# A change to a kernel

A Trainium2 kernel in raw Bass. Each change is traced through the code before it is run; then its result is given, and at the end why.

## The inputs

From the reference program:

~~~python
D_MODEL = 1024
BATCH = 1
SEQ = 512
DEPTH = 2
DEC_BATCH = 8
DEC_SEQ = 1
PAST_LEN = 256
PAGE_SIZE = 128
N_EVEN = (DEPTH + 1) // 2
N_ODD = DEPTH // 2
H_A = 4
DK_A = 64
DV_A = 2 * DK_A
Q_BLOCK = 128
H_B = 4
DK_B = 64
DV_B = 128
MLSTM_CHUNK = 128
GATE_CAP = 15.0
D_RNN = 1280
N_BLK = 5
BW = D_RNN // N_BLK
CONV_W = 4
LRU_C = 8.0
D_FF = -(-8 * D_MODEL // (3 * 256)) * 256
ALPHA = (2.0 * DEPTH) ** 0.25
BETA = (8.0 * DEPTH) ** -0.25
ALIBI_SLOPES = np.array([2.0 ** (-8.0 * (h + 1) / H_A) for h in range(H_A)], np.float32)
EVEN_SIZES = [H_A * 2 * DK_A, H_A * 2 * DK_A, H_A * DV_A, H_B * DK_B, H_B * DK_B, H_B * DV_B, H_B * DV_B, H_B, H_B]
EVEN_SPLITS = np.cumsum(EVEN_SIZES)[:-1].tolist()
P_EVEN = sum(EVEN_SIZES)
D_MIX_EVEN = H_A * DV_A + H_B * DV_B
kernel_name = "hybrid_diffattn_mlstm_rglru_decoder_step"
~~~

The reference program's inputs, by name, type and shape:

~~~text
x_prompt: float32 [1, 512, 1024]
x_sample: float32 [8, 1, 1024]
cache_k: float32 [1, 20, 128, 4, 2, 64]
cache_v: float32 [1, 20, 128, 4, 128]
state_C: float32 [1, 8, 4, 128, 64]
state_n: float32 [1, 8, 4, 64]
state_m: float32 [1, 8, 4]
state_h: float32 [1, 8, 1280]
state_conv: float32 [1, 8, 3, 1280]
page_table: int32 [8, 2]
c_prompt: float32 [1, 1024]
c_sample: float32 [8, 1024]
w_ada: float32 [2, 1024, 6144]
b_ada: float32 [2, 6144]
ln_g: float32 [2, 2, 1024]
ln_b: float32 [2, 2, 1024]
w_in_even: float32 [1, 1024, 3080]
w_out_even: float32 [1, 1024, 1024]
lam: float32 [1, 4, 64]
attn_norm_g: float32 [1, 128]
mlstm_norm_g: float32 [1, 4, 128]
b_i: float32 [1, 4]
b_f: float32 [1, 4]
w_in_odd: float32 [1, 1024, 2560]
w_out_odd: float32 [1, 1280, 1024]
conv_w: float32 [1, 4, 1280]
conv_b: float32 [1, 1280]
w_a: float32 [1, 5, 256, 256]
b_a: float32 [1, 1280]
w_x: float32 [1, 5, 256, 256]
b_x: float32 [1, 1280]
lru_lambda: float32 [1, 1280]
w_ffn_in: float32 [2, 1024, 5632]
w_ffn_out: float32 [2, 2816, 1024]
~~~

## The kernel

This version passes the check below. Parts that the changes do not touch are left out, as marked.

~~~python
from contextlib import ExitStack
import math
import numpy as np
import concourse.bass as bass
from concourse import mybir
F32 = mybir.dt.float32
F32R = mybir.dt.float32r
I32 = mybir.dt.int32
ACT = mybir.ActivationFunctionType
ALU = mybir.AluOpType
AX = mybir.AxisListType
P = 128
D = 1024
KD = D // P
SEQ = 512
NS = 8
HALF = 256
HS = NS // 2
HT = HALF + HS
H = 4
DK = 64
DV = 128
# ... lines 23 to 33 left out
BIG = 1e30
# ... lines 35 to 47 stand in the diff
    c[:, C_ID:C_ID + P] = np.eye(P)
# ... lines 49 to 58 left out
    c[:, C_DROW:C_DROW + 256] = (256 - np.arange(256))[None, :]
# ... lines 60 to 65 stand in the diff
    for b in range(8):
        for h in range(H):
# ... lines 68 to 73 left out
def plan():
    st, use, order = {}, {}, []
    def one(*keys):
        for key in keys:
            use[key] = one.g
            one.g += 1
    one.g = 0
    def stage(name, n, k, m, uses):
        s = Stage(name, n, k, m, uses)
        s.c0, s.g0 = stage.c, one.g
# ... lines 84 to 87 left out
        st[name] = s
# ... lines 89 to 93 left out
    for d in range(FIRST):
        one(("mod", d))
        if d >= 1:
            one(("sel", d - 1))
    one(("sel", FIRST - 1))
    stage("ein", 12, 8, 256, 2)
# ... lines 100 to 108 stand in the diff
        one(("bkv", i))
    one("acol", "gs", ("bc", 0), ("S", 0), ("qb", 0), ("qb", 1))
    for s in range(STEPS):
# ... lines 112 to 121 left out
        if d < NBLK:
            one(("mod", d))
        if s < 15:
# ... lines 125 to 131 stand in the diff
        if s == 6:
# ... lines 133 to 135 left out
        if s == 7:
# ... lines 137 to 146 stand in the diff
    for t in range(8):
        one(("rb", t))
    stage("eout", 4, 8, 256, 2)
    one(("ln", 0, 0), ("ln", 0, 1))
    def ffn(l):
        for hf in range(2):
# ... lines 153 to 157 left out
        st[name] = Stage(name, 5, k, 256, uses)
        st[name].chunks, st[name].groups = [], []
# ... lines 160 to 167 left out
        st[name].c0, st[name].g0 = st[name].chunks[0], st[name].groups[0][0]
# ... lines 169 to 174 left out
def trunk(nc, a, o):
    st, use, order = plan()
# ... lines 177 to 201 left out
    with ExitStack() as ctx:
        def sb(name, shape, dt=F32):
            return ctx.enter_context(nc.sbuf_tensor(name, shape, dt))
        def sem(name):
            return ctx.enter_context(nc.semaphore(name))
# ... lines 207 to 212 left out
        cn = sb("cn", [P, C_END])
# ... lines 214 to 228 left out
        sml = sb("sml", [P, 64])
# ... lines 230 to 234 left out
        ident = cn[:, C_ID:C_ID + P]
# ... lines 236 to 240 left out
        smp = nc.alloc_sbuf_tensor_at("smp", [P, 20, NS], F32, offset=base)
# ... lines 242 to 262 left out
        def am(name, shape, off, dt=F32):
            n = 4
            for x in shape[1:]:
                n *= x
            assert base + O_M + off + n <= 229368, name
            return at(name, shape, O_M + off, dt)
        vtok = am("vtok", [P, 4, 512], 0)
        bkv = am("bkv", [P, 4, 768], 8192)
        ktok = am("ktok", [P, 4, 512], 20480)
# ... lines 272 to 276 left out
        rowc = am("rowc", [P, 2, SEQ], 30720)
# ... lines 278 to 282 left out
        R = am("R", [P, 136], 35968)
# ... lines 284 to 290 left out
        sm8 = am("sm8", [P, 96], 38944)
# ... lines 292 to 294 left out
        cgain = am("cgain", [P, 32], 40096)
        rows = am("rows", [P, 6, 2, HT], 40448)
        cmd = am("cmd", [P, 4, P], 40448)
# ... lines 298 to 303 stand in the diff
        Sb = [at(f"Sb{i}", [P, 2, 512], 8 * HTB + i * 4096) for i in range(2)]
        cm = at("cm", [P, 512], 19 * HTB)
        pvrow = [at(f"pvrow{i}", [P, 512], (5 + i) * HTB) for i in range(2)]
        def slot(name, shape, i, off):
            return nc.alloc_sbuf_tensor_at(name, shape, F32, offset=split_at + 4 * (SLOT * i + off))
        WH0, WH1, WL0, WL1 = 0, 1, NSPLIT, NSPLIT + 1
        sqA = [slot("sqA0", [P, 512], WH0, 0), am("sqA1", [P, 512], 57216)]
        Pq, Sc = slot("Pq", [P, 257], WH0, 512), slot("Sc", [P, NPG, 64], WH0, 776)
        np8, ctmp = slot("np8", [P, 512], WH0, 904), slot("ctmp", [P, 256], WH0, 1416)
        Cs = slot("Cs", [P, NS, 256], WH1, 0)
        page = [slot(f"page{i}", [P, NPG, 512], WL0, i * 1024) for i in range(2)]
        stok = slot("stok", [P, 2048], WL1, 0)
        outer_k = [slot(f"outer_k{i}", [P, 512], WL1, i * 512) for i in range(2)]
        MH, ML = at("MH", [P, 8, 2, HT], O_U, F32R), at("ML", [P, 8, 2, HT], O_U + 8 * HTB, F32R)
        mxb = [at(f"mxb{i}", [P, 2, HT], (8 + i) * HTB) for i in range(2)]
        wbh = nc.alloc_sbuf_tensor_at("wbh", [P, 1408], F32R, offset=CN0 + C_MASK * 4)
        wbl = at("wbl", [P, 1408], O_L + 7 * HTB + 2048, F32R)
        wr = [[at(f"wr{i}{j}", [P, SLOT], off, F32R) for j, off in enumerate(offs)]
              for i, offs in enumerate(((25088, 33280), (4160, 12480)))]
# ... lines 323 to 346 left out
        freed = [sem(f"psum_freed{i}") for i in range(NGRP)]
# ... lines 348 to 362 left out
        h_ready, hhi_ready, hlo_ready = sem("h_ready"), sem("hhi_ready"), sem("hlo_ready")
# ... lines 364 to 370 stand in the diff
        kw_ready, pb_ready, smax_ready, w_ready = sem("kw_ready"), sem("p_ready"), sem("smax_ready"), sem("w_ready")
# ... lines 372 to 376 left out
        s_out, rss_ready, sq_rows, root_ready, r_ready = sem("sample_out"), sem("rss_ready"), sem("sq_rows"), sem("root_ready"), sem("r_ready")
# ... lines 378 to 387 left out
        def ps(g):
            return psum[g % NGRP]
# ... lines 390 to 413 left out
        def wait_filled(eng, g):
            eng.wait_ge(filled, g + 1)
        def free(ins, g):
            ins.then_inc(freed[g % NGRP], 1)
        def chain(eng, s):
            n = [0]
            def link(ins):
                n[0] += 1
                ins.then_inc(s, 1)
                eng.wait_ge(s, n[0])
            return link
        landed = {}
        def settled(eng, s, n=1):
            landed[s] = landed.get(s, 0) + n
            eng.wait_ge(s, landed[s])
# ... lines 429 to 456 left out
        def raw_free(sp, gc, it=None):
# ... lines 458 to 461 left out
            if is_ada(old):
# ... lines 463 to 466 left out
                else:
                    wait_filled(sp, use[("mod", d)])
# ... lines 469 to 471 left out
        def _(sp):
            def load(s, c, it=None):
                gc = s.chunks[c]
                slot = gc % NRAW
                raw_free(sp, gc, it)
                v = weight_view(s)
                if s.name[:2] == "fi":
                    src = v[bass.ds(c + it * NRAW, 1)].rearrange("a p k g m -> (a p) k g m") if it is not None else v[c]
                    dst = raw[slot][:].rearrange("p (k g m) -> p k g m", k=8, g=2)
                    for g in range(2):
                        sp.dma_start(dst[:, :, g], src[:, :, g]).then_inc(raw_loaded[slot], 16)
                else:
# ... lines 484 to 486 left out
                    sp.dma_start(dst[:, 0:kh], src[:, 0:kh]).then_inc(raw_loaded[slot], 16)
                    sp.dma_start(dst[:, kh:], src[:, kh:]).then_inc(raw_loaded[slot], 16)
            sp.dma_start(cn[:, 0:C_MASK], a["consts"][:, 0:C_MASK]).then_inc(consts_loaded, 16)
            sp.dma_start(xtok[:], a["x_prompt"][0].rearrange("(b p) d -> p b d", p=P)).then_inc(x_loaded, 16)
            for s in order:
# ... lines 492 to 512 left out
                turn = s.c0 > 0 and is_ada(s.c0 - 1) != is_ada(s.c0)
# ... lines 514 to 526 left out
                if s.c0 == 0:
                    sp.dma_start(cn[:, C_MASK:], a["consts"][:, C_MASK:]).then_inc(tables_loaded, 16)
# ... lines 529 to 545 left out
        def _(pool):
# ... lines 547 to 581 left out
            def load_page(i, what, b):
                for g in range(NPG):
                    pg = pool.value_load(pgt[0:1, 2 * b + g:2 * b + g + 1], min_val=0, max_val=NPOOL - 1)
                    src = a[what][0][bass.ds(pg, 1)]
                    src = src.rearrange("a p h j d -> (a p) (h j d)" if what == "cache_k" else "a p h d -> (a p) (h d)")
# ... lines 587 to 592 stand in the diff
            settled(pool, d_cleared)
# ... lines 594 to 601 left out
            for tb in range(4):
                g = use[("kv", tb)]
                pool.wait_ge(freed[g % NGRP], g // NGRP + 1)
                pool.dma_start(o["k_prompt"][0, 0, tb].rearrange("t h j d -> t (h j d)"), ktok[:, tb]).then_inc(kv_stored, 16)
# ... lines 606 to 608 left out
            for h in range(H):
                pool.dma_start(expm[32 * h + 1:32 * h + 8:2], rowc[h:h + 1, 1].rearrange("e (i q) -> e i q", i=4)).then_inc(m_spread, 16)
            pool.wait_ge(stok_ready, 2)
            pool.dma_start(o["k_sample"][0].rearrange("b t h j d -> (b t) (h j d)"), stok[0:NS, 512:1024]).then_inc(tokens_stored, 16)
            pool.dma_start(o["v_sample"][0].rearrange("b t h d -> (b t) (h d)"), stok[0:NS, 1024:1536]).then_inc(tokens_stored, 16)
            def masked_max(h):
# ... lines 615 to 618 left out
                pool.tensor_tensor(cmd[:], cm[:].rearrange("p (i q) -> p i q", i=4),
                                   cn[:, C_MASK:C_MASK + P].unsqueeze(1).broadcast_to([P, 4, P]), ALU.add).then_inc(cmd_ready, 1)
# ... lines 621 to 627 left out
            for s_ in range(STEPS):
# ... lines 629 to 634 left out
                if s_ == 7:
# ... lines 636 to 639 left out
                    pool.dma_start(o["m_sample"][0], sm8[0:NS, 0:4]).then_inc(sample_stored, 16)
                    pool.dma_start(o["n_sample"][0].rearrange("b h k -> b (h k)"), np8[0:NS, 256:512]).then_inc(sample_stored, 16)
                if s_ == 8:
                    pool.wait_ge(cgain_ready, 1)
                    C4 = Cs[:].rearrange("p b (h k) -> p b h k", h=H)
                    for b in range(NS):
                        ins = pool.tensor_tensor(C4[:, b], C4[:, b], cgain[:, 4 * b:4 * b + 4].unsqueeze(2).broadcast_to([P, H, DK]),
# ... lines 647 to 656 stand in the diff
                                   Cs[:].rearrange("p b (h k) -> p (b h) k", h=H)).then_inc(sample_stored, 16)
# ... lines 658 to 663 left out
            pool.wait_ge(tokens_stored, 32)
            pool.wait_ge(sample_stored, 48)
            pool.wait_ge(kv_stored, 64)
# ... lines 667 to 763 left out
        def middle_act(act, link, hi):
            act.wait_ge(tables_loaded, 16)
            act.wait_ge(evac, 24)
# ... lines 767 to 790 stand in the diff
                free(nc.scalar.activation(bkv[:, tb], ps(g)[:].rearrange("p a b -> p (a b)")[:, 0:768], ACT.Identity), g)
# ... lines 792 to 799 left out
            def decay(k):
# ... lines 801 to 808 left out
                nc.scalar.activation(Ex[quarter][:, 0:P], cmd[:, quarter], ACT.Exp, scale=-1.0, bias=bias).then_inc(ex_ready, 1)
# ... lines 810 to 842 left out
            def head_out(h):
# ... lines 844 to 848 left out
                nc.scalar.activation(sqM[:], num, ACT.Square).then_inc(sqm_ready, 1)
# ... lines 850 to 856 stand in the diff
                act.wait_ge(freed[g % NGRP], g // NGRP + 1)
# ... lines 858 to 862 left out
            def past_row(p):
                g = use[("pv8", p)]
                wait_filled(act, g)
                if p >= 2:
# ... lines 867 to 873 stand in the diff
            head_rows(0)
            act.wait_ge(kv_stored, 64)
# ... lines 876 to 878 left out
            for s_ in range(STEPS):
# ... lines 880 to 884 left out
                if s_ == 4:
                    act.wait_ge(dve_q, 5)
                    nc.scalar.activation(sm8[0:NS, 16:24], sm8[0:NS, 16:24], ACT.Exp).then_inc(act_q, 1)
# ... lines 888 to 895 stand in the diff
                    outputs(s_ - 2)
                if s_ == 8:
                    act.wait_ge(dve_q, 6)
                    nc.scalar.activation(Pq[0:64], Pq[0:64], ACT.Exp, bias=t32[0:64, 0, 0:1],
                                         accum_out=t32[0:64, 0, 1:2]).then_inc(act_q, 1)
# ... lines 901 to 907 left out
# ... lines 908 to 913 stand in the diff
                    for hf in range(2):
                        ins = nc.scalar.activation(rsS[:, 4:8, hf * HS:(hf + 1) * HS], proj[:, 16:20, hf, HALF:HT], ACT.Square)
# ... lines 916 to 924 stand in the diff
            settled(act, root_ready)
            act.wait_ge(stored, 16 * count["middle"])
            for t in range(8):
                g = use[("rb", t)]
                act.wait_ge(freed[g % NGRP], g // NGRP + 1)
                nc.scalar.activation(MH[:, t], mxb[t % 2][:], ACT.Identity).then_inc(mix_hi, 1)
                settled(act, mix_hi)
        @block.scalar
        def _(act):
            link = chain(act, act_step)
            def hi(c):
                if c >= n_chunks or is_ada(c):
                    return
                s = chunk_stage[c]
                act.wait_ge(raw_loaded[c % NRAW], 32 * (c // NRAW + 1))
                where = place.get(c)
                if where == "r0":
                    act.wait_ge(mix_lo, 8)
                elif where in ("u0", "bg", "u1"):
                    before = st["oing"] if s.name == "oout" else st["fi" + s.name[2:]]
                    wait_filled(act, chunk_last_use(before.chunks[-1]))
                if in_u(c):
                    for src, high, _ in u_pieces(c, int(where[1])):
                        ins = nc.scalar.activation(high, src, ACT.Identity)
                    ins.then_inc(hi_done, 1)
                    settled(act, hi_done)
                    return
                if where is not None:
                    f = chunk_floats(c)
                    nc.scalar.activation(flat(c)[0][:, 0:f], raw[c % NRAW][:, 0:f], ACT.Identity).then_inc(hi_done, 1)
                    settled(act, hi_done)
                    return
                w = pair_index[c]
                if w >= NSPLIT:
                    wait_filled(act, chunk_last_use(pair_chunks[w - NSPLIT]))
                if s.name == "gate":
                    src = raw[c % NRAW][:, 0:64].rearrange("p (k g m) -> p k g m", k=8, g=2)
                    dst = whi[w % 2][:, 0:1024].rearrange("p (k g m) -> p k g m", k=8, m=32)[:, :, 0:2, 0:4]
                    ins = nc.scalar.activation(dst, src, ACT.Identity)
                else:
                    f = chunk_floats(c)
                    ins = nc.scalar.activation(whi[w % 2][:, 0:f], raw[c % NRAW][:, 0:f], ACT.Identity)
                ins.then_inc(hi_done, 1)
                settled(act, hi_done)
# ... lines 969 to 981 left out
            def split_u0():
                for t in range(KD):
# ... lines 984 to 988 left out
                    nc.scalar.activation(UH[:, t], ub[t % 2][:], ACT.Identity).then_inc(uhi_ready, 1)
# ... lines 990 to 1002 left out
            def ln_mean(r, hf):
                g = use[("ln", r, hf)]
                act.wait_ge(sums_filled, 2 * r + hf + 1)
                nc.scalar.activation(mu[:, hf], ps(g)[:, 0, 0:HT], ACT.Identity).then_inc(mu_ready, 1)
# ... lines 1007 to 1013 left out
            def high_sample(r, hf):
                act.wait_ge(us_ready, 2 * r + hf + 1)
                nc.scalar.activation(UH[:, :, hf, HALF:HT], us[:, hf], ACT.Identity).then_inc(us_hi, 1)
# ... lines 1017 to 1065 left out
            def outputs():
# ... lines 1067 to 1077 left out
                nc.scalar.activation(ysamp[0:NS, 512:1024], ps(g)[0:NS, 1], ACT.Identity).then_inc(y_act, 1)
                settled(act, y_act)
            def ffn(l):
                for hf in range(2):
                    s = st[f"fi{l}{hf}"]
                    for c in range(s.n):
# ... lines 1084 to 1098 left out
                        nc.scalar.activation(HH[:, c], hb[c % 2][:], ACT.Identity).then_inc(hhi_ready, 1)
# ... lines 1100 to 1110 left out
            nc.scalar.activation(sp8[:, 1], sp8[:, 1], ACT.Exp, scale=-1.0).then_inc(act_q, 1)
            settled(act, act_q)
            act.wait_ge(dve_q, 2)
            nc.scalar.activation(lamr[0:1, 258:260], lamr[0:1, 256:258], ACT.Exp).then_inc(act_q, 1)
            settled(act, act_q)
            act.wait_ge(act_q, 2)
            nc.scalar.activation(sp8[:, 1], sp8[:, 1], ACT.Ln, bias=1.0).then_inc(act_q, 1)
# ... lines 1118 to 1132 left out
            def high_xc(t):
                act.wait_ge(cv_ready, t + 1)
                nc.scalar.activation(XH[:, t], xc[:, t], ACT.Identity).then_inc(xch, 1)
# ... lines 1136 to 1171 left out
            def high_y(t):
                act.wait_ge(y_ready, t + 1)
                nc.scalar.activation(YH[:, t], xc[:, t], ACT.Identity).then_inc(yhi_ready, 1)
# ... lines 1175 to 1261 left out
        def middle_dve(dve, link, lo, block_rows, block_select, scale_and_shift, gate_plus_one):
            v = nc.vector
            dve.wait_ge(tables_loaded, 16)
            v.tensor_copy(smp[:, 0:20].rearrange("p t (a b) -> p t a b", a=2), proj[:, 0:20, :, HALF:HT]).then_inc(smp_ready, 1)
            settled(dve, smp_ready)
            v.tensor_scalar(sml[0:4, 8:9], bgi[0:4, 0:1], 1.0 / 15.0, None, ALU.mult).then_inc(dve_q, 1)
# ... lines 1268 to 1272 left out
            link(v.tensor_scalar(rows[0:4, 2], x_f, -1.0, None, ALU.mult))
            v.tensor_tensor(rows[0:4, 2], rows[0:4, 2], x_f, ALU.max).then_inc(dve_q, 1)
# ... lines 1275 to 1289 stand in the diff
                                          ALU.mult, ALU.max))
            link(v.tensor_tensor(rowc[0:4, 1].rearrange("p (a b) -> p a b", a=2), tok(rows[0:4, 3]),
                                 rowc[0:4, 0].rearrange("p (a b) -> p a b", a=2), ALU.add))
            link(v.tensor_copy(rows[0:4, 5, 0, 0:8].rearrange("p (a b) -> p a b", a=2), smpl(rows[0:4, 0])))
            v.tensor_copy(rows[0:4, 5, 0, 8:16].rearrange("p (a b) -> p a b", a=2), smpl(x_f)).then_inc(rows_ready, 1)
            settled(dve, rows_ready)
            for d in range(FIRST, FIRST + EARLY):
# ... lines 1297 to 1302 stand in the diff
                free(v.tensor_copy(stok[0:NS, i * 1024:(i + 1) * 1024], ps(g)[0:NS].rearrange("p a b -> p (a b)")), g)
                dve.wait_ge(freed[g % NGRP], g // NGRP + 1)
                v.memset(sml[:, 10:11], 0.0).then_inc(stok_ready, 1)
# ... lines 1306 to 1349 left out
            def state_keys(h):
# ... lines 1351 to 1353 left out
                v.tensor_tensor(kw[:], bkv[:, :, 512 + h * DK:512 + (h + 1) * DK],
                                wl[:].unsqueeze(2).broadcast_to([P, 4, DK]), ALU.mult).then_inc(kw_ready, 1)
                settled(dve, kw_ready)
            def past_products(b):
# ... lines 1358 to 1361 left out
                v.tensor_tensor(K, K, ps(g)[:, 0:1, :].broadcast_to([P, NPG, 512]), ALU.mult).then_inc(prod_ready, 1)
# ... lines 1363 to 1373 left out
            sel8 = cn[0:NS, C_SEL:C_SEL + 1024].rearrange("p (b m) -> p b m", b=8)
            q_, k_ = stok[0:NS, 1536:1792], stok[0:NS, 1792:2048]
            w8, g8 = sm8[0:NS, 16:20], sm8[0:NS, 20:24]
# ... lines 1377 to 1382 stand in the diff
                    link(v.tensor_reduce(sm8[0:NS, 40 + 4 * i:44 + 4 * i], np8[0:NS, 256:512].rearrange("p (r d) -> p r d", d=DK),
# ... lines 1384 to 1386 left out
                v.scalar_tensor_tensor(Comb[0:64], cn[0:64, C_COMB + 32:C_COMB + 64], neglam[0:64, 0:1],
                                       cn[0:64, C_COMB:C_COMB + 32], ALU.mult, ALU.add).then_inc(comb_ready, 1)
                settled(dve, comb_ready)
            def sample_gates():
# ... lines 1391 to 1394 left out
                v.tensor_tensor(sm8[0:NS, 20:24], sm8[0:NS, 4:8], sm8[0:NS, 0:4], ALU.subtract).then_inc(dve_q, 1)
# ... lines 1396 to 1401 left out
            def pack_states():
                dve.wait_ge(act_q, 9)
# ... lines 1404 to 1413 left out
                v.tensor_tensor(pack[:, 12:16], g8, sm8[0:NS, 56:60], ALU.mult).then_inc(pack_ready, 1)
# ... lines 1415 to 1419 left out
            def spread_pack():
# ... lines 1421 to 1424 left out
                v.tensor_copy(cgain[:].rearrange("p (b h) -> p b h", h=H), pks[:, :, 0:4]).then_inc(cgain_ready, 1)
# ... lines 1426 to 1442 left out
            def state_values():
                g = use["mv"]
                wait_filled(dve, g)
                dve.wait_ge(tokens_stored, 32)
                free(v.tensor_copy(stok[0:NS, 1024:1536], ps(g)[0:NS, 0]), g)
                dve.wait_ge(freed[g % NGRP], g // NGRP + 1)
            def past_probabilities():
                dve.wait_ge(act_q, 10)
# ... lines 1451 to 1461 left out
            def past_out(p):
                g = use[("turn", p)]
                wait_filled(dve, g)
                c0 = HALF + 2 * (p % 2)
                free(v.tensor_tensor(proj[:, 0:4, p // 2, c0:c0 + 2], ps(g)[:, 0, 0:8].rearrange("p (h e) -> p h e", h=H),
                                     t32[:, 0].rearrange("p (h b) -> p h b", h=H)[:, :, 2 * p:2 * p + 2], ALU.add), g)
                dve.wait_ge(freed[g % NGRP], g // NGRP + 1)
# ... lines 1469 to 1477 left out
            def state_sums(p):
# ... lines 1479 to 1489 left out
                v.memset(sml[:, 10:11], 0.0).then_inc(c_new, 1)
                settled(dve, c_new)
            for s_ in range(STEPS):
# ... lines 1493 to 1506 left out
                if s_ == 10:
                    past_weights()
# ... lines 1509 to 1516 stand in the diff
                    weights(s_ - 1)
                if s_ < 16:
                    decayed(s_)
                    if quarter == 3:
# ... lines 1521 to 1527 stand in the diff
                if s_ == 0:
# ... lines 1529 to 1539 left out
                if s_ == 9:
# ... lines 1541 to 1547 stand in the diff
                        if hf == 0:
# ... lines 1549 to 1560 stand in the diff
            link(v.tensor_tensor(x, x, proj[:, 20:24, :, HALF:HT], ALU.mult))
            dve.wait_ge(den_ready, H)
            dve.wait_ge(expm_ready, 1)
            link(v.tensor_tensor(Dn[:], Dn[:], expm[:], ALU.max))
            link(v.scalar_tensor_tensor(Dn[:], Dn[:], EPS, Dn[:], ALU.mult, ALU.mult))
# ... lines 1566 to 1571 stand in the diff
            for hh in range(H):
                rr = slice(32 * hh, 32 * hh + 8)
                ins = v.tensor_scalar(R[rr, P:P + 8], ps(g)[rr, 1, 0:8], EPS, None, ALU.add)
            free(ins, g)
# ... lines 1576 to 1584 stand in the diff
                dve.wait_ge(mix_hi, t + 1)
                v.tensor_tensor(ML[:, t], mxb[t % 2][:], MH[:, t].bitcast(F32), ALU.subtract).then_inc(mix_lo, 1)
                settled(dve, mix_lo)
            for t in range(8):
# ... lines 1589 to 1595 left out
                dve.wait_ge(freed[g % NGRP], g // NGRP + 1)
# ... lines 1597 to 1602 stand in the diff
            v = nc.vector
            def lo(c):
                if c >= n_chunks or is_ada(c):
                    return
                s = chunk_stage[c]
                w = split_index[c]
                dve.wait_ge(hi_done, w + 1)
                if in_u(c):
                    for src, high, low in u_pieces(c, int(place[c][1])):
                        ins = v.tensor_tensor(low, src, high.bitcast(F32), ALU.subtract)
                    ins.then_inc(lo_done, 1)
                    dve.wait_ge(lo_done, w + 1)
                    return
                if s.name == "gate":
                    src = raw[c % NRAW][:, 0:64].rearrange("p (k g m) -> p k g m", k=8, g=2)
                    vh = flat(c)[0][:, 0:1024].rearrange("p (k g m) -> p k g m", k=8, m=32)[:, :, 0:2, 0:4]
                    vl = flat(c)[1][:, 0:1024].rearrange("p (k g m) -> p k g m", k=8, m=32)[:, :, 0:2, 0:4]
                    ins = v.tensor_tensor(vl, src, vh.bitcast(F32), ALU.subtract)
                else:
                    f = chunk_floats(c)
                    wh, wl_ = flat(c)
                    ins = v.tensor_tensor(wl_[:, 0:f], raw[c % NRAW][:, 0:f], wh[:, 0:f].bitcast(F32), ALU.subtract)
                ins.then_inc(lo_done, 1)
                dve.wait_ge(lo_done, w + 1)
# ... lines 1627 to 1652 left out
            def decay_and_lambda():
# ... lines 1654 to 1664 left out
                dve.wait_ge(act_q, 3)
# ... lines 1666 to 1676 left out
            def block_select(d):
                g = use[("sel", d)]
                wait_filled(dve, g)
                l, r0 = d // 12, 4 * (d % 12)
                b = bT[:, l * 48 + r0:l * 48 + r0 + 4].unsqueeze(2).broadcast_to([P, 4, 9])
                free(v.tensor_tensor(modT[l][:, r0:r0 + 4], ps(g)[:, 0, 0:36].rearrange("p (r c) -> p r c", c=9), b, ALU.add), g)
                dve.wait_ge(freed[g % NGRP], g // NGRP + 1)
# ... lines 1684 to 1686 left out
            def gate_plus_one(l, j):
                gt = part(2 * l + j, 2)
                link(v.tensor_scalar(gt, gt, 1.0, None, ALU.add))
            def scale_and_shift(q):
                r = q - 1
                link(v.tensor_scalar(G9[:, q], part(q, 1), 1.0, None, ALU.add))
                if r < 0:
                    link(v.tensor_copy(B9[:, q], part(q, 0)))
                else:
                    lb = lnT[:, :, 4 + r:5 + r].broadcast_to([P, KD, 9])
                    lg = lnT[:, :, r:r + 1].broadcast_to([P, KD, 9])
                    link(v.tensor_tensor(B9[:, q], G9[:, q], lb, ALU.mult))
                    link(v.tensor_tensor(B9[:, q], B9[:, q], part(q, 0), ALU.add))
                    link(v.tensor_tensor(G9[:, q], G9[:, q], lg, ALU.mult))
# ... lines 1701 to 1769 left out
            def ln_rstd(r, hf):
                dve.wait_ge(sd_ready, 2 * r + hf + 1)
                v.reciprocal(rstd[:, hf], tv[:, hf]).then_inc(rstd_ready, 1)
# ... lines 1773 to 1869 left out
            for c in range(s.n):
                for m in range(2):
                    t, g = 2 * c + m, s.g0 + 2 * c + m
                    wait_filled(dve, g)
                    scale = 0.125 if t < 4 or 12 <= t < 14 else 1.0
# ... lines 1875 to 1877 left out
                v.memset(sml[:, 5:6], 0.0).then_inc(evac, 2)
# ... lines 1879 to 1989 left out
            for i, key in enumerate(("osA", "osB")):
# ... lines 1991 to 1997 left out
                v.memset(sml[:, 7:8], 0.0).then_inc(out_ready, 1)
# ... lines 1999 to 2016 left out
        def middle_pe(pe, begin, done, block_products, block_turn):
# ... lines 2018 to 2021 left out
# ... lines 2022 to 2036 stand in the diff
# ... lines 2037 to 2057 left out
            T.transpose(ps(g)[0:NS, 0, 0:4], rows[0:4, 5, 0, 0:8], ident[0:4, 0:4])
            done(T.transpose(ps(g)[0:NS, 0, 4:8], rows[0:4, 5, 0, 8:16], ident[0:4, 0:4]))
# ... lines 2060 to 2066 stand in the diff
                begin(g)
# ... lines 2068 to 2116 left out
            def pv(u):
# ... lines 2118 to 2122 left out
                for kb in range(i + 1):
                    ins = T.matmul(ps(g)[:, 0, 0:P], vtok[:, kb, h * DV:(h + 1) * DV], wTb[u % 2][:, kb * P:(kb + 1) * P],
                                   start=(kb == 0), stop=(kb == i))
                done(ins)
# ... lines 2127 to 2142 stand in the diff
                g = use["st"]
# ... lines 2144 to 2162 left out
            def past_values(p):
                g = use[("pv8", p)]
                begin(g)
                pe.wait_ge(wts_ready, 1)
                for e in range(2):
                    pe.wait_ge(past_loaded[e], 32 * (4 + p + 1))
                    for pg in range(NPG):
                        j = 32 * (2 * e + pg)
                        ins = T.matmul(ps(g)[j:j + 32, 0], wTs[:, pg], page[e][:, pg], start=True, stop=True)
                done(ins)
            def past_turn(p):
                g = use[("turn", p)]
                begin(g)
                gv = use[("pv8", p)]
                pe.wait_ge(freed[gv % NGRP], gv // NGRP + 1)
                for h in range(H):
                    ins = T.matmul(ps(g)[:, 0, 2 * h:2 * h + 2], pvrow[p % 2][:, h * DV:(h + 1) * DV],
                                   cn[:, C_PV + 8 * p + 2 * h:C_PV + 8 * p + 2 * h + 2], start=True, stop=True)
                done(ins)
            def outer(p):
                g = use[("oc", p)]
                begin(g)
# ... lines 2185 to 2191 stand in the diff
                begin(g)
# ... lines 2193 to 2212 left out
            for s_ in range(STEPS):
# ... lines 2214 to 2223 left out
                if d < NBLK:
                    block_products(d)
                if s_ < 15:
# ... lines 2227 to 2233 stand in the diff
                if s_ == 6:
# ... lines 2235 to 2239 left out
                    state_values()
# ... lines 2241 to 2250 stand in the diff
            pe.wait_ge(r_ready, 1)
            for t in range(8):
# ... lines 2253 to 2266 stand in the diff
            T = nc.tensor
# ... lines 2268 to 2270 left out
            def done(ins, n=1):
                ins.then_inc(filled, n)
# ... lines 2273 to 2420 left out
            def block_products(d):
                g = use[("mod", d)]
                begin(g)
                s = st["ada0" if d < FIRST else "adaB"]
                for e in range(2):
                    gc = s.c0 + 2 * (d - (0 if d < FIRST else FIRST)) + e
                    pe.wait_ge(raw_loaded[gc % NRAW], 32 * (gc // NRAW + 1))
                    for k in range(4):
                        for j in range(4):
                            w0 = k * 512 + j * P
                            ins = T.matmul(ps(g)[32 * j:32 * j + 32, 0, 0:P], cF[:, 4 * e + k], raw[gc % NRAW][:, w0:w0 + P],
                                           start=(e == 0 and k == 0), stop=(e == 1 and k == 3))
                    if e == 0:
                        ins.then_inc(half_done, 1)
                done(ins)
# ... lines 2436 to 2488 left out
            def turn(hf, k0, k1, first=False):
# ... lines 2490 to 2523 left out
    arrays, ins = {}, {}
# ... lines 2525 to 2527 left out
        ins[name] = nc.dram_tensor(f"in_{name}", arr.shape, mybir.dt.from_np(arr.dtype), kind="ExternalInput").ap()
# ... lines 2529 to 2532 left out
~~~

## The check

Each version is built for the chip and then run in the instruction-level simulator with its race detector on. The run must end, and the outputs must be finite and agree with the reference within bounds. A version can fail by a data race, a semaphore race, a deadlock, NaN or inf, wrong values, a read of memory that it has not written, or a refusal by the build. The simulator fills memory that was never written with NaN and refuses most reads of bytes that still belong to an earlier tile.

## Change 1, to the kernel above

~~~diff
--- before.py
+++ after.py
@@ -35,13 +35,14 @@
 EPS = 1e-5
 NRAW, NSPLIT, NGRP = 4, 2, 4
 SLOT = 2048
-STEPS, NBLK, FIRST, EARLY = 18, 24, 4, 4
+STEPS, NBLK, FIRST, EARLY = 18, 24, 4, 3
+PAST_AT, TURN_AT = {10: 0, 12: 1, 13: 2, 15: 3}, {11: 0, 13: 1, 14: 2, 16: 3}
 MIX = [("oinx", 0), ("oinx", 1), ("oinx", 2), ("wax", 0), ("oinx", 3), ("wax", 1), ("oinx", 4), ("wax", 2), ("oing", 0),
        ("oing", 1), ("wax", 3), ("wax", 4), ("oing", 2), ("oing", 3), ("oing", 4)]
 NEARLY = 6
 C_ID, C_ADA, C_MASK, C_DIST, C_SEL, C_COMB, C_SLOPE, C_DROW = 0, 128, 168, 296, 808, 1832, 1896, 1897
-C_SELV, C_ONE, C_PV = 2154, 2218, 2282
-C_END = 2314
+C_SELV, C_ONE, C_PV, C_HEAD = 2154, 2218, 2282, 2314
+C_END = 2318
 def constants():
     c = np.zeros((P, C_END), np.float32)
     i = np.arange(P)
@@ -60,6 +61,8 @@
     for r in range(9):
         for j in range(4):
             c[32 * j + r, C_ADA + 9 * j + r] = 1.0
+    for h in range(H):
+        c[32 * h:32 * h + 32, C_HEAD + h] = 1.0
     for t in range(8):
         c[:, C_SELV + 8 * t + t] = 1.0 / DV
         c[:, C_ONE + 8 * t + t] = 1.0
@@ -100,9 +103,11 @@
     stage("gate", 1, 8, 128, 1)
     one("lam")
     stage("adaB", 2 * (NBLK - FIRST), 4, 512, 0)
-    for i in range(EARLY):
-        one(("kv", i), ("mod", FIRST + i))
-        if i >= 1:
+    for i in range(4):
+        one(("kv", i))
+        if i < EARLY:
+            one(("mod", FIRST + i))
+        if 1 <= i <= EARLY:
             one(("sel", FIRST + i - 1))
     one("stokA", "stokB")
     for i in range(4):
@@ -125,7 +130,7 @@
             one(("S", s + 1))
         if 1 <= s < 17:
             one(("T", s - 1))
-        if d <= NBLK:
+        if s >= 1 and d <= NBLK:
             one(("sel", d - 1))
         if s < 6:
             one(("qb", s + 2))
@@ -137,10 +142,10 @@
             one("st", "mv")
         if s == 9:
             one("wT", ("oc", 0))
-        if 11 <= s <= 14:
-            one(("turn", s - 11))
-        if 10 <= s <= 13:
-            one(("pv8", s - 10))
+        if s in TURN_AT:
+            one(("turn", TURN_AT[s]))
+        if s in PAST_AT:
+            one(("pv8", PAST_AT[s]))
         if s == 12:
             one(("oc", 1))
     one(("rms", 3))
@@ -298,6 +303,7 @@
         sqM = am("sqM", [P, 512], 42496)
         Wb = [am(f"Wb{i}", [P, 512], 44960 + i * 2048) for i in range(2)]
         wTb = [am(f"wTb{i}", [P, 512], 49056 + i * 2048) for i in range(2)]
+        R4 = am("R4", [P, H, 136], 44960)
         CN = am("CN", [P, H, P], 53152)
         st8 = [am(f"st8{i}", [P, 8], 55200 + i * 32) for i in range(2)]
         modrow = am("modrow", [P, 2, P], 56192)
@@ -364,7 +370,7 @@
         evac = sem("proj_evacuated")
         act_q, dve_q = sem("act_answer"), sem("dve_ask")
         lam_ready, smp_ready, rows_ready, stok_ready = sem("lam_ready"), sem("smp_ready"), sem("rows_ready"), sem("stok_ready")
-        kv_stored, tokens_stored, sample_stored = sem("kv_stored"), sem("tokens_stored"), sem("sample_stored")
+        kv_stored, zeroed, tokens_stored, sample_stored = sem("kv_stored"), sem("zeroed"), sem("tokens_stored"), sem("sample_stored")
         past_loaded = [sem(f"past_loaded{i}") for i in range(2)]
         state_loaded, state_n_loaded, m_spread, d_cleared = (sem(n) for n in ("state_loaded", "state_n_loaded", "m_spread", "d_cleared"))
         cmd_ready, ex_ready, wl_ready = sem("cmd_ready"), sem("ex_ready"), sem("wl_ready")
@@ -587,6 +593,8 @@
                     pool.dma_start(page[i][:, g], src).then_inc(past_loaded[i], 16)
             pool.memset(R[:], 1.0).then_inc(d_cleared, 1)
             settled(pool, d_cleared)
+            pool.memset(sm8[:], 0.0).then_inc(d_cleared, 1)
+            settled(pool, d_cleared)
             pool.memset(Dn[:], 0.0).then_inc(d_cleared, 1)
             settled(pool, d_cleared)
             pool.memset(expm[:], 0.0).then_inc(d_cleared, 1)
@@ -647,10 +655,11 @@
                                                  ALU.mult)
                     ins.then_inc(c_scaled, 1)
                     settled(pool, c_scaled)
-                if 11 <= s_ <= 13:
-                    wait_filled(pool, use[("pv8", s_ - 11)])
+                if s_ in (11, 13, 14):
+                    p = TURN_AT[s_]
+                    wait_filled(pool, use[("pv8", p)])
                     for e in range(2):
-                        load_page(e, "cache_v", 2 * (s_ - 10) + e)
+                        load_page(e, "cache_v", 2 * (p + 1) + e)
                 if s_ == 14:
                     pool.wait_ge(c_new, 2)
                     pool.dma_start(o["C_sample"][0].rearrange("b h v k -> v (b h) k"),
@@ -767,24 +776,33 @@
             nc.scalar.activation(proj[:, 20:24], proj[:, 20:24], ACT.Sigmoid).then_inc(act_q, 1)
             settled(act, act_q)
             act.wait_ge(act_q, 4)
+            def token_rows(tb):
+                g = use[("kv", tb)]
+                wait_filled(act, g)
+                link(nc.scalar.activation(ktok[:, tb], ps(g)[:, 0], ACT.Identity))
+                free(nc.scalar.activation(vtok[:, tb], ps(g)[:, 1], ACT.Identity), g)
+                act.wait_ge(freed[g % NGRP], g // NGRP + 1)
             g = use_gate
             wait_filled(act, g)
             act.wait_ge(dve_q, 3)
             nc.scalar.activation(rows[0:4, 0], ps(g)[0:4, :, 0:HT], ACT.Tanh, scale=1.0 / 15.0,
                                  bias=sml[0:4, 8:9]).then_inc(act_q, 1)
             settled(act, act_q)
+            zeros = cn[:, C_DIST:C_DIST + 512]
+            nc.scalar.activation(rowc[:, 0], zeros, ACT.Copy, scale=0.0).then_inc(zeroed, 1)
+            settled(act, zeroed)
+            token_rows(0)
             act.wait_ge(dve_q, 4)
             nc.scalar.activation(rows[0:4, 2], rows[0:4, 2], ACT.Exp, scale=-1.0).then_inc(act_q, 1)
             settled(act, act_q)
             act.wait_ge(act_q, 6)
             nc.scalar.activation(rows[0:4, 2], rows[0:4, 2], ACT.Ln, bias=1.0).then_inc(act_q, 1)
             settled(act, act_q)
-            for tb in range(4):
-                g = use[("kv", tb)]
-                wait_filled(act, g)
-                link(nc.scalar.activation(ktok[:, tb], ps(g)[:, 0], ACT.Identity))
-                free(nc.scalar.activation(vtok[:, tb], ps(g)[:, 1], ACT.Identity), g)
-                act.wait_ge(freed[g % NGRP], g // NGRP + 1)
+            nc.scalar.activation(stok[:, 0:1536].rearrange("p (a b) -> p a b", a=3), zeros.unsqueeze(1).broadcast_to([P, 3, 512]),
+                                 ACT.Copy, scale=0.0).then_inc(zeroed, 1)
+            settled(act, zeroed)
+            for tb in range(1, 4):
+                token_rows(tb)
             for tb in range(4):
                 g = use[("bkv", tb)]
                 wait_filled(act, g)
@@ -850,7 +868,7 @@
                 settled(act, sqm_ready)
                 nc.scalar.activation(tok(proj[:, 16 + h]), num.rearrange("p (a b) -> p a b", a=2), ACT.Identity).then_inc(num_ready, 1)
                 settled(act, num_ready)
-                act.wait_ge(d_cleared, 2)
+                act.wait_ge(d_cleared, 3)
                 nc.scalar.activation(Dn[32 * h:32 * h + 8], ps(g)[32 * h:32 * h + 8, 1, 0:P], ACT.Abs).then_inc(den_ready, 1)
                 settled(act, den_ready)
                 free(nc.scalar.activation(CN[:, h], ps(g)[:, 1, P:2 * P], ACT.Identity), g)
@@ -867,7 +885,7 @@
                     wait_filled(act, use[("turn", p - 2)])
                 free(nc.scalar.activation(pvrow[p % 2][:], ps(g)[:, 0], ACT.Identity), g)
                 act.wait_ge(freed[g % NGRP], g // NGRP + 1)
-            act.wait_ge(d_cleared, 3)
+            act.wait_ge(d_cleared, 4)
             act.wait_ge(m_spread, 64)
             nc.scalar.activation(expm[:], expm[:], ACT.Exp, scale=-1.0).then_inc(expm_ready, 1)
             settled(act, expm_ready)
@@ -888,8 +906,8 @@
                     settled(act, act_q)
                     nc.scalar.activation(sm8[0:NS, 24:28], sm8[0:NS, 0:4], ACT.Exp, scale=-1.0).then_inc(act_q, 1)
                     settled(act, act_q)
-                if 11 <= s_ <= 14:
-                    past_row(s_ - 11)
+                if s_ in TURN_AT:
+                    past_row(TURN_AT[s_])
                 if s_ in (7, 11, 15):
                     square_rows((s_ - 7) // 4)
                 if s_ >= 2:
@@ -908,6 +926,10 @@
                 if s_ < 16 and quarter == 0:
                     state_weights(h)
                 if s_ == 16:
+                    act.wait_ge(tokens_stored, 32)
+                    act.wait_ge(sample_stored, 48)
+                    hi(st["eout"].c0)
+                if s_ == 17:
                     act.wait_ge(s_out, 1)
                     for hf in range(2):
                         nc.scalar.activation(rsS[:, 0:4, hf * HS:(hf + 1) * HS], proj[:, 0:4, hf, HALF:HT], ACT.Square)
@@ -916,9 +938,6 @@
                     ins.then_inc(rss_ready, 1)
                     settled(act, rss_ready)
                     link(nc.scalar.activation(sml[:, 12:13], epsc[:], ACT.Sqrt))
-                    act.wait_ge(tokens_stored, 32)
-                    act.wait_ge(sample_stored, 48)
-                    hi(st["eout"].c0)
             hi(st["eout"].c0 + 1)
             act.wait_ge(sq_rows, 1)
             nc.scalar.activation(R[:], R[:], ACT.Sqrt).then_inc(root_ready, 1)
@@ -1275,15 +1294,18 @@
             settled(dve, dve_q)
             dve.wait_ge(dve_q, 4)
             link(v.tensor_scalar(x_f, x_f, 0.0, None, ALU.min))
+            dve.wait_ge(act_q, 5)
+            free(v.tensor_copy(sml[0:1, 11:12], ps(g)[0:1, 0, 0:1]), g)
+            dve.wait_ge(freed[g % NGRP], g // NGRP + 1)
+            link(v.tensor_scalar(rows[0:4, 0], rows[0:4, 0], 15.0, None, ALU.mult))
             dve.wait_ge(act_q, 7)
-            free(v.tensor_scalar(rows[0:4, 0], rows[0:4, 0], 15.0, None, ALU.mult), g)
-            dve.wait_ge(freed[g % NGRP], g // NGRP + 1)
             link(v.tensor_tensor(x_f, x_f, rows[0:4, 2], ALU.subtract))
             one_row = ones[0:4, 0:1].broadcast_to([4, HALF])
             for hf in range(2):
                 ini = 0.0 if hf == 0 else rows[0:4, 3, 0, HALF - 1:HALF]
                 link(v.tensor_tensor_scan(rows[0:4, 3, hf, 0:HALF], one_row, x_f[:, hf, 0:HALF], ini, ALU.mult, ALU.add))
             link(v.tensor_tensor(tok(rows[0:4, 4]), tok(rows[0:4, 0]), tok(rows[0:4, 3]), ALU.subtract))
+            dve.wait_ge(zeroed, 1)
             for hf in range(2):
                 ini = 0.0 if hf == 0 else rowc[0:4, 0, HALF - 1:HALF]
                 link(v.tensor_tensor_scan(rowc[0:4, 0, hf * HALF:(hf + 1) * HALF], one_row, rows[0:4, 4, hf, 0:HALF], ini,
@@ -1297,6 +1319,8 @@
                 block_rows(d)
                 if d > FIRST:
                     block_select(d - 1)
+            block_select(FIRST + EARLY - 1)
+            dve.wait_ge(zeroed, 2)
             for i, key in enumerate(("stokA", "stokB")):
                 g = use[key]
                 wait_filled(dve, g)
@@ -1377,6 +1401,7 @@
             bv = smp[:, 16:20].rearrange("p h b -> p b h")
             bc = lambda x: x.unsqueeze(2).broadcast_to([NS, H, DK])
             def own_scores():
+                dve.wait_ge(d_cleared, 4)
                 for i in range(2):
                     link(v.tensor_tensor(np8[0:NS, 256:512], stok[0:NS, 256 * i:256 * (i + 1)], stok[0:NS, 512 + 256 * i:768 + 256 * i],
                                          ALU.mult))
@@ -1509,8 +1534,8 @@
                     state_sums(0)
                 if s_ == 13:
                     state_sums(1)
-                if 12 <= s_ <= 15:
-                    past_out(s_ - 12)
+                if s_ - 1 in TURN_AT:
+                    past_out(TURN_AT[s_ - 1])
                 if s_ < 16:
                     maxima(s_)
                 if 1 <= s_ < 17:
@@ -1521,7 +1546,7 @@
                         state_keys(h)
                 if d < NBLK:
                     block_rows(d)
-                if d <= NBLK:
+                if s_ >= 1 and d <= NBLK:
                     block_select(d - 1)
                 if s_ <= 6:
                     past_sums(s_ + 1)
@@ -1541,7 +1566,11 @@
                     past_probabilities()
                 if s_ == 10:
                     outer_keys(1)
-                if s_ == 15:
+                if s_ == 9:
+                    gate_plus_one(0, 0)
+                    scale_and_shift(1)
+                    gate_plus_one(0, 1)
+                if s_ == 17:
                     hv = hS[:].rearrange("p (b h) -> p b h", h=H)
                     for hf in range(2):
                         ins = v.tensor_copy(proj[:, 16:20, hf, HALF:HT], hv[:, hf * HS:(hf + 1) * HS].rearrange("p b h -> p h b"))
@@ -1549,12 +1578,6 @@
                             link(ins)
                     ins.then_inc(s_out, 1)
                     settled(dve, s_out)
-            gate_plus_one(0, 0)
-            scale_and_shift(1)
-            gate_plus_one(0, 1)
-            for j in range(2):
-                scale_and_shift(2 + j)
-                gate_plus_one(1, j)
             lo(st["eout"].c0)
             dve.wait_ge(rss_ready, 1)
             x = proj[:, 16:20, :, HALF:HT]
@@ -1566,6 +1589,7 @@
             g = use[("rms", 2)]
             dve.wait_ge(freed[g % NGRP], g // NGRP + 1)
             link(v.tensor_tensor(R[0:96, 0:P], R[0:96, 0:P], Dn[0:96], ALU.add))
+            lo(st["eout"].c0 + 1)
             g = use[("rms", 3)]
             wait_filled(dve, g)
             v.tensor_tensor(R[96:104, 0:P], ps(g)[96:104, 0, 0:P], Dn[96:104], ALU.add)
@@ -1576,9 +1600,10 @@
             dve.wait_ge(freed[g % NGRP], g // NGRP + 1)
             v.memset(sml[:, 10:11], 0.0).then_inc(sq_rows, 1)
             settled(dve, sq_rows)
-            lo(st["eout"].c0 + 1)
             dve.wait_ge(root_ready, 1)
-            v.reciprocal(R[:], R[:]).then_inc(r_ready, 1)
+            link(v.reciprocal(R[:], R[:]))
+            v.tensor_tensor(R4[:], R[:].unsqueeze(1).broadcast_to([P, H, 136]),
+                            cn[:, C_HEAD:C_HEAD + H].unsqueeze(2).broadcast_to([P, H, 136]), ALU.mult).then_inc(r_ready, 1)
             settled(dve, r_ready)
             dve.wait_ge(gated, H)
             def low_mixed(t):
@@ -1597,6 +1622,9 @@
                 if t >= 1:
                     low_mixed(t - 1)
             low_mixed(7)
+            for j in range(2):
+                scale_and_shift(2 + j)
+                gate_plus_one(1, j)
         @block.vector
         def _(dve):
             link = chain(dve, dve_step)
@@ -2022,15 +2050,16 @@
             begin(use["lam"])
             pe.wait_ge(lam_ready, 1)
             done(T.matmul(ps(use["lam"])[:, 0, 0:1], ones[0:1, :], neglr[0:1], start=True, stop=True))
-            pe.wait_ge(evac, 24)
+            pe.wait_ge(evac, 12)
             for tb in range(4):
                 g = use[("kv", tb)]
                 begin(g)
                 for i in range(8):
                     ins = T.transpose(ps(g)[:, i // 4, (i % 4) * P:(i % 4 + 1) * P], blk(4 + i, tb), ident)
                 done(ins)
-                block_products(FIRST + tb)
-                if tb >= 1:
+                if tb < EARLY:
+                    block_products(FIRST + tb)
+                if 1 <= tb <= EARLY:
                     block_turn(FIRST + tb - 1)
             pe.wait_ge(smp_ready, 1)
             for key, first in (("stokA", 0), ("stokB", 8)):
@@ -2060,7 +2089,7 @@
             def head_rows(h):
                 g = use[("bc", h)]
                 begin(g)
-                done(T.matmul(ps(g)[:, 0], cn[0:4, C_SEL + h * P:C_SEL + (h + 1) * P], rowc[0:4, 0], start=True, stop=True))
+                done(T.matmul(ps(g)[:, 0], cn[:, C_SEL + h * P:C_SEL + (h + 1) * P], rowc[:, 0], start=True, stop=True))
             def head_scores(h, s_):
                 p0 = 64 * (h % 2)
                 g = use[("mS", h, s_)]
@@ -2127,16 +2156,16 @@
             def query_rows(b):
                 g = use[("qb", b)]
                 begin(g)
-                pe.wait_ge(stok_ready, 2)
-                sel = cn[0:NS, C_SEL + b * P:C_SEL + (b + 1) * P]
-                T.matmul(ps(g)[:, 0], sel, stok[0:NS, 0:512], start=True, stop=True)
-                done(T.matmul(ps(g)[:, 1, 0:256], sel, stok[0:NS, 1536:1792], start=True, stop=True))
+                for i, t in enumerate((0, 1, 2, 3, 12, 13)):
+                    ins = T.matmul(ps(g)[:, i // 4, (i % 4) * P:(i % 4 + 1) * P], smp[:, t, b:b + 1].broadcast_to([P, P]), ident,
+                                   start=True, stop=True)
+                done(ins)
             def spread_pack():
                 g = use["pk"]
                 begin(g)
                 pe.wait_ge(pack_ready, 1)
                 for b in range(NS):
-                    ins = T.matmul(ps(g)[:, 0, 16 * b:16 * b + 16], cn[0:NS, C_SEL + b * P:C_SEL + (b + 1) * P], sm8[0:NS, 64:80],
+                    ins = T.matmul(ps(g)[:, 0, 16 * b:16 * b + 16], cn[:, C_SEL + b * P:C_SEL + (b + 1) * P], sm8[:, 64:80],
                                    start=True, stop=True)
                 done(ins)
             def past_scores():
@@ -2185,7 +2214,7 @@
                 pe.wait_ge(outer_ready, p + 1)
                 for e in range(2):
                     h = 2 * p + e
-                    ins = T.matmul(ps(g)[:, e], stok[0:NS, 1024 + h * DV:1024 + (h + 1) * DV], outer_k[e][0:NS], start=True, stop=True)
+                    ins = T.matmul(ps(g)[:, e], stok[:, 1024 + h * DV:1024 + (h + 1) * DV], outer_k[e][:], start=True, stop=True)
                 done(ins)
             def square_sums(h):
                 g = use[("rms", h)]
@@ -2227,7 +2256,7 @@
                     scores(s_ + 1)
                 if 1 <= s_ < 17:
                     transposes(s_ - 1)
-                if d <= NBLK:
+                if s_ >= 1 and d <= NBLK:
                     block_turn(d - 1)
                 if s_ < 6:
                     query_rows(s_ + 2)
@@ -2241,10 +2270,10 @@
                 if s_ == 9:
                     past_weights()
                     outer(0)
-                if 11 <= s_ <= 14:
-                    past_turn(s_ - 11)
-                if 10 <= s_ <= 13:
-                    past_values(s_ - 10)
+                if s_ in TURN_AT:
+                    past_turn(TURN_AT[s_])
+                if s_ in PAST_AT:
+                    past_values(PAST_AT[s_])
                 if s_ == 12:
                     outer(1)
             square_sums(3)
@@ -2253,14 +2282,13 @@
                 g = use[("rb", t)]
                 begin(g)
                 h, j = t % 4, t // 4
-                rr = slice(32 * h, 32 * h + 8)
                 for i in range(4):
                     b = 2 * i + j
-                    T.matmul(ps(g)[:, i // 2, (i % 2) * P:(i % 2 + 1) * P], cn[rr, C_SEL + b * P:C_SEL + (b + 1) * P], R[rr, 0:P],
+                    T.matmul(ps(g)[:, i // 2, (i % 2) * P:(i % 2 + 1) * P], cn[:, C_SEL + b * P:C_SEL + (b + 1) * P], R4[:, h, 0:P],
                              start=True, stop=True)
                 for hf in range(2):
-                    ins = T.matmul(ps(g)[:, hf, HALF:HT], cn[rr, C_SEL + j * P:C_SEL + (j + 1) * P],
-                                   R[rr, P + hf * HS:P + (hf + 1) * HS], start=True, stop=True)
+                    ins = T.matmul(ps(g)[:, hf, HALF:HT], cn[:, C_SEL + j * P:C_SEL + (j + 1) * P],
+                                   R4[:, h, P + hf * HS:P + (hf + 1) * HS], start=True, stop=True)
                 done(ins)
         @block.tensor
         def _(pe):
~~~

### Trace

1. Hunks in order.
- EARLY 4→3, `PAST_AT`, `TURN_AT`, `C_HEAD` columns 2314..2317, `C_END` 2318.
- plan: kv/mod/sel groups regrouped; `sel` skipped at s=0; turn/pv8 follow the tables.
- New `R4` [P,4,136] at 44960; new semaphore `zeroed`.
- Pool: `memset(sm8)` becomes the second `d_cleared` increment; V pages load at steps 11, 13, 14.
- ACT: `token_rows`, zeroing of `rowc[:, 0]` and `stok[:, 0:1536]`; `d_cleared` waits 3 and 4; `hi(eout.c0)` at step 16, `s_out` wait at 17.
- DVE: gate PSUM freed by a one-element copy; `zeroed` waits; `block_select(6)` early; scale/gate calls moved; `s_out` at 17; `lo(c0+1)` earlier; `R4` product.
- PE: `evac` 24→12; `head_rows`, `spread_pack`, `outer`, `rb` matmuls widen to 128 partitions; `query_rows` reads `smp`.

2. Group order of mod/sel. Plan: kv0, mod4, kv1, mod5, sel4, kv2, mod6, sel5, kv3, sel6. PE issues the same: `tb < EARLY` gives mod 4..6, `1 <= tb <= EARLY` gives turns 4..6. DVE runs rows 4, 5, 6, selects 4, 5, then `block_select(6)`. The line forming `d` is left out; with `d = FIRST+EARLY+s`, s=0 gives d=7, and sel6 is skipped alike in plan, PE and DVE. At s=16, d=23 takes mod23; at s=17, d=24 takes sel23. All 24 blocks are covered.

3. `evac` 12. The evacuation adds 2 per chunk after tiles 2c, 2c+1, so 12 means tiles 0..11. The kv transposes read `blk(4+i, tb)`, tiles 4..11. Later PE readers sit behind `pe.wait_ge(smp_ready, 1)`, incremented by DVE after its whole evacuation loop.

4. `d_cleared`: R=1, sm8=2, Dn=3, expm=4. `head_out` needs Dn and waits 3; the expm Exp waits 4; `own_scores` waits 4 before writing `sm8`. Each increment is followed by `settled`, so values are unambiguous.

5. Gate PSUM. ACT's Tanh (act_q 5) reads `ps(g)[0:4]`; DVE's copy reads it after `wait_ge(act_q, 5)`, then frees. The ×15 on `rows[0:4, 0]` also follows act_q 5. The subtract reading `rows[0:4, 2]` stays behind act_q 7. ACT's `token_rows(0)` waits for PE's kv0, which needs `lam` and a free slot; DVE issues dve_q 4 before its wait for act_q 5, and the gate free follows act_q 5, which ACT issues before `token_rows(0)`. No cycle appears.

6. `rowc` zeroing. ACT writes all 128 partitions of `rowc[:, 0]`, source `cn[:, 296:808]` behind `tables_loaded`. DVE's scans wait `zeroed` 1. `head_rows` reads `rowc[:, 0]`; the rows 0..3 come via `rows_ready`, chained after `zeroed` 1. Rows 4..127 hold 0, so any selector value there contributes nothing.

7. Where `stok` lives. `stok = slot("stok", [P, 2048], WL1, 0)`, with `WL1 = NSPLIT+1 = 3`, the second low-half weight buffer. The old first write was DVE's `tensor_copy` after `wait_filled(stokA)`, which lies after every earlier PE group. The new first write is ACT's zeroing, after the Ln. Who last used WL1? Pair chunks alternate by `w % 2`: ein has 12 chunks, w=0..11, gate is w=12. So ein chunk 11 uses WL1 and gate uses WL0. PE's reads of ein chunk 11 precede the gate group; ACT passed `wait_filled(act, use_gate)` and `token_rows(0)` (filled for kv0). DVE's `lo` write of chunk 11 precedes `evac` 24, which ACT waited for. The Trainium skill, "PSUM — Partial Sum Buffer", states matmuls complete in program order, so WL1 is free. DVE's copies wait `zeroed` 2.

8. `outer` widened. `outer_k[i] = slot(..., WL1, i*512)`, aliasing `stok[:, 0:1024]`. The matmul now reads `outer_k[e][:]` and `stok[:, 1024+h*128 : ...]`, up to column 1536, on 128 partitions. Rows 0..7 of `outer_k` are written by DVE's `outer_keys`, whose body is left out. Rows 8..127 of those bytes were written under the name `stok` by the ACT zeroing, not under `outer_k`. Does the simulator count them as belonging to another tensor? The passing code reads `outer_k[e][0:NS]`, with 8-row writes, so it never tested this. Other aliases in the passing code (`cmd` over `rows`, `MH` over `vtok`) are written under their own name before reading. The check states that most reads of bytes still belonging to an earlier tile are refused. The last writer of partitions 8..127 of those bytes is the tensor `stok`. The sources for `outer_keys`, `sel8` and `np8[0:NS, ...]`, have 8 rows, consistent with an 8-row write. The zeroing span 0:1536 covering 0:1024, which no widened `stok` read needs (only 1024:1536 is read), shows the zero rows of `outer_k` are meant to come from that `stok` write. This read at step 9, `outer(0)`, is the suspect.

9. `spread_pack` reads `sm8[:, 64:80]`: rows 8..127 written by the memset under `sm8`, ordered through `own_scores`' wait and `pack_ready`. Offsets: `R` 35968+544, `sm8` 38944+384; the alias lines between are left out.

10. `query_rows`. The stationary operand `smp[:, t, b:b+1].broadcast_to([P, P])` has step 0 along the free dimension, in fp32; out[m, n] = smp[n, t, b], the row broadcast to all partitions, filling 512 columns in bank 0 and 256 in bank 1. Each matmul has start set on disjoint columns and nothing accumulates. `smp` columns follow `(a b)`, matching b. PE's `smp_ready` wait precedes. `smp` sits at offset `base`; `cm` at 19·HTB and `pvrow` at 5·HTB are well above its 640 bytes. The Trainium skill does not say whether a zero step is accepted there; refusal is a residual risk.

11. Past pipeline. PE: pv8 at 10, 12, 13, 15; turns at 11, 13, 14, 16, turn before pv8 within a step, as in plan. Pool at 11 waits pv8(0), loads b=2,3; at 13 pv8(1), b=4,5; at 14 pv8(2), b=6,7. Counts `32*(4+p+1)` unchanged. ACT `past_row(p)` at 11, 13, 14, 16, waiting turn p−2. DVE `past_out` at 12, 14, 15, 17, before `s_out` at 17. Pool's step-14 `c_new` 2 comes from DVE step 13. ACT step 16 waits `sample_stored` 48, reached by step 14's store; WL0 is overwritten only by `lo`, after DVE's loop and `past_out(3)`.

12. `lo(c0+1)` writes WL1 after `hi_done`; ACT runs `hi(c0+1)` after `rss_ready`, before `sq_rows`, so no cycle. `R4` spans 2176 bytes, 44960..47136, over `Wb[0]` and 128 bytes of `Wb[1]`; their PE readers (transposes, steps ≤16) precede rms3, which DVE waited for. `R` is initialised to 1.0, so reciprocals of unused rows are finite, and the `C_HEAD` mask zeroes other heads. `R4` is written whole under its own name.

13. `scale_and_shift(1)`, `gate_plus_one(0, ·)` at step 9 need blocks ≤11, selected by step 5 (d−1=11). Layer-1 calls follow sel23 at step 17.

14. Weighing. Semaphore counts, group orders and moved waits close. Two risks stand: a build refusal of the broadcast stationary operand, earliest but unsupported by any printed rule, and the 128-row read of `outer_k` whose rows 8..127 were last written as `stok`, which would occur on every schedule. The forecast is a refused read at `outer(0)`.

Verdict before the run: it reads memory that it has not written, or goes out of bounds (chance of passing: 42 in 100).

### Result

The version read memory that it had not written, or went out of bounds.

~~~text
RuntimeError: Attempt to read data for sbuf tensor outer_k0_124 (id: 113) accessed memory that's potentially conflicting with
  - stok_123 (line 314, 
~~~

## Trying a fix

Step 8 found this fault: `outer_k0_124` (id 113) is `outer_k[0]`, read on 128 partitions in `outer(0)`. Line 314 belongs to `stok_123`, whose zeroing still owns rows 8 to 127; the message is cut there. `outer_k[1]` has the same slip, so both need zeros under their own names.

~~~diff
--- before.py
+++ after.py
@@ -799,6 +799,7 @@
             nc.scalar.activation(rows[0:4, 2], rows[0:4, 2], ACT.Ln, bias=1.0).then_inc(act_q, 1)
             settled(act, act_q)
-            nc.scalar.activation(stok[:, 0:1536].rearrange("p (a b) -> p a b", a=3), zeros.unsqueeze(1).broadcast_to([P, 3, 512]),
-                                 ACT.Copy, scale=0.0).then_inc(zeroed, 1)
+            for dst in (outer_k[0][:], outer_k[1][:], stok[:, 1024:1536]):
+                ins = nc.scalar.activation(dst, zeros, ACT.Copy, scale=0.0)
+            ins.then_inc(zeroed, 1)
             settled(act, zeroed)
             for tb in range(1, 4):
~~~

Rows 8 to 127 of both `outer_k` tensors now get zeros under the name that `outer` reads, and `stok` keeps its own zeros in columns 1024 to 1535. The 8-row `stok` copies and the later 8-row `outer_k` writes follow in the old order, and `zeroed` still reaches 2. The left-out body of `outer_keys` likely rewrites all of rows 0 to 7. The main risk is a later fault that the refused read hid. Chance of passing: 76 in 100.

The patched version passed the check.

The run confirms that zeros written under the names `outer_k[0]` and `outer_k[1]` make the widened reads in `outer` acceptable. The same bytes get the same zeros as before, so the patch quiets the check rather than changing the data; it was not run on a chip. It gives up no part of the change. The body of `outer_keys` is left out, but the pass supports the guess that it rewrites all of rows 0 to 7: the `stok` copies take those bytes after the zeroing, and `outer` then reads them as `outer_k` without a refusal.

## Why change 1 failed

The rule comes from the check and the message: most reads of bytes that still belong to another tensor are refused, even at the same address and with the right values. The `slot` line for `outer_k` stands in the earlier passing kernel too, where the slice `[0:NS]` kept the read to rows that `outer_keys` likely writes under that name; its body is left out.

On a chip (not run) rows 8..127 as read would likely be the zeros in the failing version as well, ordered by `dve.wait_ge(zeroed, 2)` and then `outer_ready`, so likely only the checker objects.

The trace in hindsight. Step 8 decided it, and it inferred the 8-row write of `outer_keys` from its sources, since the body is left out. Step 12 contradicts step 7: with gate at w=12, `eout.c0` is w=13 and `c0+1` is w=14, so `lo(c0+1)` writes WL0, not WL1, and it is `lo(c0)` that writes WL1. Both come after DVE's loop, so the outcome does not turn on it. Step 2 assumed the unprinted `d = FIRST+EARLY+s`, step 7 the pair numbering, step 10 the value of `HTB`, and step 13 the blocks that the moved calls need. The second risk, the zero-step operand `smp[:, t, b:b+1].broadcast_to([P, P])`, stands in the patched version too, so the build and the simulator accept it.

To carry over. When a read of a hand-placed SBUF tensor is widened to more partitions, check which tensor name last wrote the newly read rows: the simulator refuses most reads of bytes last written through an overlapping tensor, even at the same address and with the right values, and accepts them when they were written under the name that is read.
